# Forward pass of an LRU, an RWKV and two feed-forward blocks

A Trainium2 kernel in Tile, and a series of changes to it. Each change is traced through the code, then its result is given.

The kernel runs an LRU block, a feed-forward block, an RWKV block and a second feed-forward block over 512 tokens, with the residual kept in `x` and spilled to `xd` for the RWKV block. Most projections split float32 into a high and a low part and accumulate three matmuls per product in PSUM banks; the scalar and vector engines evacuate and transform the results. In the RWKV block `prepare` builds the scaled operands in `AR` and `BK`, `solve` inverts the within-chunk triangular systems into `LTs`, and 16 calls of `step` carry the state, eight for each half of the heads. Side work is written as generators in lanes: `background` adds credit to a lane and advances its first generator once per whole credit, so the credits fix the order in which the code issues writes and reads. Semaphores and slots follow from that order, with 21 slots for tag `b4`, eight for `bank` and three for `sq`.

## The inputs

The reference program's inputs, by name, type and shape:

~~~text
x: float32 [1, 512, 1024]
lru_norm: float32 [1, 1024]
lru_w_in: float32 [1, 1024, 2048]
lru_b_in: float32 [1, 2048]
lru_conv_w: float32 [1, 4, 1024]
lru_conv_b: float32 [1, 1024]
lru_gate_w: float32 [1, 2, 16, 64, 64]
lru_gate_b: float32 [1, 2, 16, 64]
lru_lambda: float32 [1, 1024]
lru_w_out: float32 [1, 1024, 1024]
lru_b_out: float32 [1, 1024]
rwkv_norm: float32 [1, 1024]
rwkv_mix: float32 [1, 6, 1024]
rwkv_w_rkv: float32 [1, 3, 1024, 1024]
rwkv_w0: float32 [1, 1024]
rwkv_w1: float32 [1, 1024, 64]
rwkv_w2: float32 [1, 64, 1024]
rwkv_a0: float32 [1, 1024]
rwkv_a1: float32 [1, 1024, 64]
rwkv_a2: float32 [1, 64, 1024]
rwkv_g1: float32 [1, 1024, 160]
rwkv_g2: float32 [1, 160, 1024]
rwkv_k_k: float32 [1, 1024]
rwkv_k_a: float32 [1, 1024]
rwkv_r_k: float32 [1, 16, 64]
rwkv_ln_w: float32 [1, 1024]
rwkv_ln_b: float32 [1, 1024]
rwkv_w_out: float32 [1, 1024, 1024]
ffn_norm: float32 [2, 1024]
ffn_w_up: float32 [2, 1024, 6144]
ffn_conv_w: float32 [2, 3, 3072]
ffn_conv_b: float32 [2, 3072]
ffn_w_down: float32 [2, 3072, 1024]
final_norm: float32 [1024]
~~~

## The kernel

This version passes the check below. Parts that the changes do not touch are left out, as marked.

~~~python
from contextlib import ExitStack
import concourse.bass as bass
import concourse.tile as tile
from concourse import mybir
from concourse.masks import make_identity
F32 = mybir.dt.float32
F32R = mybir.dt.float32r
AF = mybir.ActivationFunctionType
ALU = mybir.AluOpType
AX = mybir.AxisListType
PSUM = bass.MemoryType.PSUM
DRAM = bass.MemoryType.DRAM
P = 128
D = 1024
T = 512
KB = D // P
DFF = 3072
FB = DFF // P
C = 64
NC = T // C
EPS = 1e-6
GN_EPS = 64e-5
DECAY_C = 0.6065306597126334
N4 = 21
PARAMS = [
    [("lru_b_in", 16), ("lru_conv_w", 32), ("lru_conv_b", 8),
     ("lru_gate_b", 16), ("lru_lambda", 8), ("lru_b_out", 8),
     ("rwkv_norm", 8), ("rwkv_w0", 8), ("rwkv_a0", 8), ("rwkv_k_k", 8)],
    [("rwkv_mix", 48), ("rwkv_k_a", 8), ("rwkv_r_k", 8), ("rwkv_ln_w", 8),
     ("rwkv_ln_b", 8), ("ffn_norm", 16)],
    [("ffn_conv_w0", 72), ("ffn_conv_b0", 24)],
    [("ffn_conv_w1", 72), ("ffn_conv_b1", 24)],
]
class Kernel:
    def __init__(self, ctx, tc, I, out):
        self.ctx, self.tc, self.nc, self.I, self.out = ctx, tc, tc.nc, I, out
    def mm3(self, ps, w, x, start, stop):
        nc = self.nc
        wh, wl = w
        xh, xl = x
        nc.tensor.matmul(ps, wh, xh, start=start, stop=False)
        nc.tensor.matmul(ps, wh, xl, start=False, stop=False)
        nc.tensor.matmul(ps, wl, xh, start=False, stop=stop)
    def push(self, task, lane=0):
        self.tasks[lane].append(task)
    def background(self, n, lane=0):
        tasks = self.tasks[lane]
        self.due[lane] += n
        while self.due[lane] >= 1:
            self.due[lane] -= 1
            while tasks and next(tasks[0], None) is None:
                tasks.pop(0)
    def drain(self):
        for lane, tasks in enumerate(self.tasks):
            while tasks:
                self.background(1, lane)
    def bank(self, name="ps"):
        return self.psum.tile([P, 512], F32, tag="bank", name=name, bufs=8)
    def b4(self, dt, shape, name):
        return self.xsp.tile([P] + list(shape), dt, tag="b4", name=name, bufs=N4)
    def pair(self, name):
        t = self.b4(F32R, (2, T), name)
        return t[:, 0], t[:, 1]
    def split(self, src, hi, lo, dve=False):
        (self.nc.vector.tensor_copy if dve else self.nc.scalar.copy)(hi, src)
        self.nc.vector.tensor_tensor(lo, src, hi.bitcast(F32), ALU.subtract)
    def plan_weights(self):
        I = self.I
        plan = []
        def add(w, r0, c0, k=2):
            plan.append((w[r0 : r0 + k * P, c0 : c0 + D // k].rearrange("(k p) c -> p k c", p=P), k))
        def full(w, groups, rows=8):
            for g in groups:
                for k in range(0, rows, 2):
                    add(w, k * P, g * 512)
        def ffn(l):
            up, dn = I["ffn_w_up"][l], I["ffn_w_down"][l]
            def gu(third):
                for sub in range(2):
                    for half in range(2):
                        for k in range(0, 8, 2):
                            add(up, k * P, half * DFF + third * 1024 + sub * 512)
            def dd(third):
                for g in range(2):
                    for k in range(0, 8, 2):
                        add(dn, third * 1024 + k * P, g * 512)
            gu(0)
            gu(1)
            dd(0)
            gu(2)
            dd(1)
            dd(2)
        full(I["lru_w_in"][0], [2, 3, 0, 1])
        full(I["lru_w_out"][0], [0, 1])
        ffn(0)
        for i in (1, 0):
            full(I["rwkv_w_rkv"][0, i], [0, 1])
        for g in range(4):
            for k in range(0, 8, 4):
                add(I["rwkv_w_rkv"][0, 2], k * P, g * 256, 4)
        for h in range(2):
            for g in range(4):
                add(I["rwkv_w_out"][0], h * 512, g * 256, 4)
        ffn(1)
        self.plan = plan
        self.loaded, self.splitted = {}, {}
        self.n_load = self.n_split = self.n_used = 0
    def weights_load(self, upto):
        while self.n_load < min(upto, len(self.plan)):
            i = self.n_load
# ... lines 111 to 114 left out
            self.n_load += 1
    def weights_split(self, upto):
        while self.n_split < min(upto, len(self.plan)):
            i = self.n_split
# ... lines 119 to 126 left out
    def next_weights(self):
# ... lines 128 to 130 left out
        self.n_used += 1
        return self.splitted.pop(i)
    def project_gen(self, xs, evac, nob=4, kb=8, kc=2, join=2):
        pss = [self.bank(f"acc{o}") for o in range(nob)]
        n = kb // kc
        for cs in [[c] for c in range(n - join)] + [list(range(max(n - join, 0), n))]:
            ws = [self.next_weights() for _ in cs]
            for o in range(nob):
                for c, (wh, wl) in zip(cs, ws):
                    for k in range(kc):
                        kk = c * kc + k
                        self.mm3(pss[o], (wh[:, k, o * P : (o + 1) * P], wl[:, k, o * P : (o + 1) * P]),
                                 xs[kk], kk == 0, kk == kb - 1)
                        if k % 2:
                            if kk == kb - 1:
                                evac(o, pss[o])
                            last = o == nob - 1 and k == kc - 1 and c == cs[-1]
                            half = len(cs) == 2 and 2 * o + 2 == nob and k == kc - 1 and c == cs[-1]
                            yield c + 1 if last else c if half else 0
    def project(self, *args, after=None, rate=2, rate1=0, **kw):
        for c in self.project_gen(*args, **kw):
            self.background(rate)
            self.background(rate1, 1)
            if c and after:
                after(c - 1)
    def setup(self):
        self.tasks, self.due = ([], [], []), [0, 0, 0]
        nc, tc, ctx = self.nc, self.tc, self.ctx
        self.const = ctx.enter_context(tc.tile_pool(name="const", bufs=1))
        self.psum = ctx.enter_context(tc.tile_pool(name="psum", bufs=1, space=PSUM))
        self.xsp = ctx.enter_context(tc.tile_pool(name="xsp", bufs=1))
        dram = ctx.enter_context(tc.tile_pool(name="dram", bufs=1, space=DRAM))
        self.xd = dram.tile([P, KB, T], F32, name="xd")
        self.tgd = dram.tile([160, T], F32, name="tgd")
        c = self.const
        self.x = c.tile([P, KB, T], F32, name="x")
        self.ident = c.tile([P, P], F32, name="ident")
        make_identity(nc, self.ident)
        self.inv_d = c.tile([P, 1], F32, name="inv_d")
        nc.vector.memset(self.inv_d, 1.0 / D)
        half = lambda i: slice(i * 64, i * 64 + 64)
        self.masks = ms = [c.tile([P, 2, C], F32, name=f"mask{q}") for q in range(2)]
        for q in range(2):
            nc.gpsimd.memset(ms[q], 1.0)
            for e in range(2):
                for z in range(2):
                    m = ms[q][half(e), z, :]
                    nc.gpsimd.affine_select(m, m, [[1, C]], ALU.is_gt if z != q else ALU.is_ge, 0.0, base=0, channel_multiplier=-1)
        self.mhalf = c.tile([P, 1], F32, name="mhalf")
        nc.vector.memset(self.mhalf, -0.5)
        self.pv = c.tile([P, 4 * P], F32, name="pv")
        self.col = {}
        for g, group in enumerate(PARAMS):
            r = 0
            for name, n in group:
                self.col[name] = g * P + r
                r += n
    def load_params(self):
        nc, I = self.nc, self.I
        raw = self.xsp.tile([P, 4, P], F32, tag="sq", name="pvraw", bufs=3)
# ... lines 191 to 207 left out
    def params_rest(self):
# ... lines 209 to 212 left out
        self.om = self.const.tile([P, 48], F32, name="om")
        self.oka = self.const.tile([P, 8], F32, name="oka")
        self.nkk = self.const.tile([P, 8], F32, name="nkk")
# ... lines 216 to 219 left out
    def vec(self, name, i, n=1):
        c = self.col[name] + i
        return self.pv[:, c : c + n]
    def norm_begin(self):
        self.sqacc = self.xsp.tile([P, T], F32, tag="sq", name="sqacc", bufs=3)
    def norm_block(self, cb, gain, room=None):
        nc = self.nc
        xb = self.x[:, cb, :]
        hi, lo = room or self.pair(f"xs{cb}")
        nc.scalar.mul(hi, xb, gain)
        nc.vector.scalar_tensor_tensor(lo, xb, gain, hi.bitcast(F32), ALU.mult, ALU.subtract)
        if cb == 0:
            nc.scalar.activation(self.sqacc, xb, AF.Square)
        else:
            sq = self.xsp.tile([P, T], F32, tag="sq", name="sq", bufs=3)
            nc.scalar.activation(sq, xb, AF.Square)
            nc.vector.tensor_tensor(self.sqacc, self.sqacc, sq, ALU.add)
        return hi, lo
    def norm_end(self):
# ... lines 239 to 242 left out
        ms = self.xsp.tile([P, 4], F32, tag="ms", name="ms", bufs=2)
        nc.vector.tensor_scalar(ms, ps[:, :4], EPS, None, ALU.add)
        return self.inverse_root(ms)
    def inverse_root(self, ms):
        nc = self.nc
        rs = self.xsp.tile([P, 4], F32, tag="rs", name="rs", bufs=2)
# ... lines 249 to 252 left out
        rb = self.xsp.tile([P, T], F32, tag="sq", name="rb", bufs=3)
        nc.scalar.copy(rb, pb)
        return rb
    def load_x(self):
# ... lines 257 to 259 left out
        ln = self.const.tile([P, 8], F32, name="ln")
        lnr = self.const.tile([8, P], F32, name="lnr")
# ... lines 262 to 270 left out
        self.ssq = self.const.tile([P, 4, 4], F32, name="ssq4")
# ... lines 272 to 281 left out
        def squares(i):
            for b in range(4):
                sq = self.xsp.tile([P, 256], F32, tag="sq", name="sqin", bufs=3)
                self.tc.keep_in_program_order(nc.scalar.activation(sq, xin[i][:, b, :], AF.Square, accum_out=self.ssq[:, b, i : i + 1]))
        return xs, block, squares
    def lru(self):
        nc, tc, I = self.nc, self.tc, self.I
        xs, block, squares = self.load_x()
        with tc.tile_pool(name="lru", bufs=1) as pool:
            def t(tag, bufs, dt=F32, n=T):
                return pool.tile([P, n], dt, tag=tag, name=tag, bufs=bufs)
# ... lines 293 to 297 left out
            gh = pool.tile([P, 2, 8, P], F32R, name="gh")
            gl = pool.tile([P, 2, 8, P], F32R, name="gl")
            nsp, sp, hsp, cb2, nb = (pool.tile([P, 8], F32, name=n) for n in ("nsp8", "sp8", "hsp8", "cb2", "nb"))
            graws = []
            def gate_weights():
                lam = self.vec("lru_lambda", 0, 8)
                y, s, s2 = (pool.tile([P, 8], F32, name=n) for n in ("spy", "sps", "sps2"))
                nc.scalar.activation(y, lam, AF.Abs)
                nc.scalar.activation(y, y, AF.Exp, scale=-1.0)
                nc.vector.tensor_scalar(s, y, 2.0, None, ALU.add)
                nc.vector.reciprocal(s, s)
                nc.vector.tensor_tensor(s, s, y, ALU.mult)
                nc.vector.tensor_tensor(s2, s, s, ALU.mult)
                nc.vector.memset(sp, 1.0 / 17)
                yield 1
                for j in range(7, -1, -1):
                    nc.vector.tensor_tensor(sp, sp, s2, ALU.mult)
                    nc.vector.tensor_scalar(sp, sp, 1.0 / (2 * j + 1), None, ALU.add)
                yield 1
                nc.vector.tensor_tensor(sp, sp, s, ALU.mult)
                nc.vector.tensor_scalar(sp, sp, 16.0, None, ALU.mult)
                nc.vector.tensor_scalar(s, lam, -8.0, 0.0, ALU.mult, ALU.max)
                nc.vector.tensor_tensor(sp, sp, s, ALU.add)
                nc.vector.tensor_scalar(nsp, sp, -1.0, None, ALU.mult)
                nc.vector.tensor_scalar(hsp, sp, 0.5, None, ALU.mult)
                bu = self.vec("lru_b_in", 8, 8)
                nc.vector.tensor_tensor(cb2, self.vec("lru_conv_w", 0, 8), self.vec("lru_conv_w", 8, 8), ALU.add)
                for j in range(2, 4):
                    nc.vector.tensor_tensor(cb2, cb2, self.vec("lru_conv_w", 8 * j, 8), ALU.add)
                nc.vector.tensor_tensor(cb2, cb2, bu, ALU.mult)
                nc.vector.tensor_tensor(cb2, cb2, self.vec("lru_conv_b", 0, 8), ALU.add)
                nc.vector.tensor_scalar(nb, bu, -1.0, None, ALU.mult)
                yield 1
                yield from self.params_rest()
                for g in range(2):
                    graws.append(self.b4(F32, (8, P), "graw"))
                    nc.gpsimd.memset(graws[g], 0.0)
                    for e in range(2):
                        src = I["lru_gate_w"][0, g].rearrange("(b e) c d -> e c b d", e=2)[e]
                        nc.sync.dma_start(graws[g][e * 64 : (e + 1) * 64, :, e * 64 : (e + 1) * 64], src)
                    yield 1
                for g in range(2):
                    self.split(graws[g], gh[:, g], gl[:, g])
                    yield 1
            st, us, rbs = {}, {}, []
            def first(c):
# ... lines 344 to 351 left out
                elif c == 2:
                    ms = self.xsp.tile([P, 4], F32, tag="ms", name="ms", bufs=2)
# ... lines 354 to 400 left out
            def gated(bs):
# ... lines 402 to 404 left out
                for b in bs:
# ... lines 406 to 409 left out
                    else:
                        ox = pool.tile([P, 2, T], F32R, tag="out", name="out", bufs=4)
# ... lines 412 to 425 left out
            def fin(b, ps):
                xb = self.x[:, b, :]
                nc.vector.scalar_tensor_tensor(xb, ps, self.vec("lru_b_out", b), xb, ALU.add, ALU.add)
                xs2[b] = self.norm_block(b, self.vec("ffn_norm", b))
# ... lines 430 to 432 left out
    def ffn(self, l, xs, finish, after=None):
        nc, tc = self.nc, self.tc
        last = l == 1
        with tc.tile_pool(name=f"ffn{l}", bufs=1) as pool:
            def t(tag, bufs, dt=F32, n=T):
                return pool.tile([P, n], dt, tag=tag, name=tag, bufs=bufs)
            rbs = []
            gpads = [pool.tile([P, T + 2], F32, name=f"gpad{i}") for i in range(2)]
# ... lines 441 to 443 left out
            if last:
                xtok = pool.tile([P, 4, D], F32, name="xtok")
# ... lines 446 to 458 left out
            def gate_up(third):
                hid = []
                for sub in range(2):
# ... lines 462 to 473 left out
                    def up(o, ps):
# ... lines 475 to 479 left out
                        else:
                            hx = pool.tile([P, 2, T], F32R, tag="hid", name="hid", bufs=12)
# ... lines 482 to 530 left out
    def lora_weights(self):
        nc, I = self.nc, self.I
        self.lora = {}
        def rows(name):
            return I[name][0].rearrange("(k p) c -> p k c", p=P)
# ... lines 536 to 544 left out
        for key, v in (("wa0", self.om), ("wa1", mix)):
# ... lines 546 to 552 left out
            yield 1
        g = self.b4(F32, (KB, P), "graw")
        nc.sync.dma_start(g, rows("rwkv_g1")[:, :, 0:P])
        t = self.b4(F32, (KB, 64), "lt")
        scaled(t[:, :, 0:32], gg2, self.om, 5, 32)
        scaled(t[:, :, 32:64], gg2, mix, 5, 32)
        s = self.b4(F32R, (2, KB, 64), "g2")
        self.split(t, s[:, 0], s[:, 1])
        self.lora["g2"] = (s[:, 0], s[:, 1])
        yield 1
        for key, v in (("g0", self.om), ("g1", mix)):
            t = self.b4(F32, (KB, P), "lt")
            scaled(t, g, v, 5, P)
            yield 1
            hi, lo = self.b4(F32R, (KB, P), key), self.b4(F32R, (KB, P), key)
            self.split(t, hi, lo)
            self.lora[key] = (hi, lo)
            yield 1
    def rwkv(self):
        nc, tc = self.nc, self.tc
        x = self.x
        with tc.tile_pool(name="rbig", bufs=1) as big:
            PC = big.tile([P, KB, NC], F32, name="PC")
            selk = big.tile([P, KB, 8], F32, name="selk")
            early = [big.tile([P, 2, 2, T], F32R, tag=f"LT{i}", name=f"early{i}", bufs=1) for i in range(2)]
            again = lambda name, *shape, dt=F32: big.tile([P] + list(shape), dt, tag=name, name=name, bufs=1)
            self.LT, self.big = lambda i: again(f"LT{i}", 32, C), big
            with tc.tile_pool(name="rl", bufs=1) as pool:
                AR, BK = ([again(f"{part}{i}", 4, 4, 4 * C) for i in range(2)] for part in ("AR", "BK"))
                mk, mr = self.rwkv_lora_k(pool, AR, BK, early)
            LTs = {}
            with tc.tile_pool(name="rk", bufs=1) as pool:
                mv = self.rwkv_krv(pool, mk, mr, AR, BK, PC, selk, LTs)
            with tc.tile_pool(name="rch", bufs=1) as pool:
                return self.rwkv_chunks(pool, mv, AR, BK, PC, selk, LTs, again)
    def mix(self, i, cb, at=None, late=False, dve=False):
        nc, h = self.nc, self.x
        mt = self.xsp.tile([P, T], F32, tag="sq", name="mt", bufs=3)
        v = self.om[:, i * 8 + cb : i * 8 + cb + 1]
        if dve:
            nc.vector.tensor_scalar(mt, h[:, cb, :], v, None, ALU.mult)
        else:
            m = nc.scalar.mul(mt, h[:, cb, :], v)
            if late:
# ... lines 597 to 599 left out
        self.split(mt, hi, lo, dve)
        return hi, lo
    def mixes(self, i, out):
        for cb in range(len(out), KB):
            out.append(self.mix(i, cb, late=True, dve=i == 0))
            yield 1
    @staticmethod
    def inner(t, b):
        return t[b // 4][:, b % 4, :, C : 3 * C].rearrange("p c (q t) -> p c q t", t=C)
    @staticmethod
    def outer(t, b):
        return t[b // 4][:, b % 4].rearrange("p c (q t) -> p c q t", t=C)[:, :, 0::3, :]
    @staticmethod
    def bytok(t):
        return t.rearrange("p (c q t) -> p c q t", q=2, t=C)
    def rwkv_lora(self, xs):
        nc = self.nc
        self.drain()
        L = self.lora
        w = lambda key, cb: (L[key][0][:, cb, :], L[key][1][:, cb, :])
        ps = {}
        self.mk, rbs = [], []
        def first(*keys):
            for key in keys:
                ps[key] = self.bank("l" + key)
            for cb in range(KB):
                for key in keys:
                    self.mm3(ps[key][0:64] if key == "g2" else ps[key], w(key, cb), xs[cb], cb == 0, cb == KB - 1)
                if cb == 3 and not rbs:
                    rbs.append(self.norm_end())
        def mixes(n):
            for cb in range(len(self.mk), n):
                nc.vector.scalar_tensor_tensor(self.x[:, cb, :], self.x[:, cb, :], self.vec("rwkv_norm", cb), rbs[0], ALU.mult, ALU.mult)
                self.mk.append(self.mix(1, cb))
        first("wa0", "wa1")
        mixes(4)
        first("g0", "g1")
        mixes(7)
        first("g2")
        rb = rbs[0]
        self.first = ps, rb
    def rwkv_lora_k(self, pool, AR, BK, early):
        nc, I = self.nc, self.I
        (ps, rb), mk = self.first, self.mk
        def shifted(cur, old, name):
            f = pool.tile([P, T], F32, tag="lf", name=name, bufs=2)
            g = pool.tile([P, T + 1], F32, tag="lo", name=name, bufs=1)
# ... lines 647 to 651 left out
        tw, ta = pool.tile([P, T], F32R, name="tw"), pool.tile([P, T], F32R, name="ta")
# ... lines 653 to 660 left out
        def gate():
# ... lines 662 to 665 left out
            f2 = pool.tile([P, T], F32, tag="lf", name="lf2", bufs=2)[0:64]
            f3 = pool.tile([P, T + 1], F32, tag="lo", name="lf3", bufs=1)[0:32]
# ... lines 668 to 674 left out
        def second():
            keep = pool.tile([P, 2, C], F32, name="keep")
# ... lines 677 to 691 left out
            for b in range(KB):
# ... lines 693 to 696 left out
                sg = pool.tile([P, T], F32, tag="sg", name="sg", bufs=2)
# ... lines 698 to 716 left out
        self.drain()
        return mk, mr
    def rwkv_krv(self, pool, mk, mr, AR, BK, PC, selk, LTs):
        nc = self.nc
        def t(tag, bufs):
            return pool.tile([P, T], F32, tag=tag, name=tag, bufs=bufs)
        sel = pool.tile([P, 4, 8], F32, name="sel")
        nkk = pool.tile([P, KB, 8], F32, name="nkk")
        for m in (sel, selk, nkk):
            nc.gpsimd.memset(m, 0.0)
        for e in range(2):
            hb = slice(e * 64, e * 64 + 64)
            for b in range(4):
                nc.gpsimd.memset(sel[hb, b, 2 * b + e : 2 * b + e + 1], 1.0)
            for b in range(KB):
                c = 2 * (b % 4) + e
                nc.gpsimd.tensor_copy(selk[hb, b, c : c + 1], self.vec("rwkv_r_k", b)[hb])
                nc.gpsimd.tensor_copy(nkk[hb, b, c : c + 1], self.nkk[hb, b : b + 1])
        back = self.b4(F32, (KB, P), "back")
        for b in range(KB):
            psb = self.bank("back")
            nc.tensor.transpose(psb[0:8, 0:P], nkk[:, b, :], self.ident)
            nc.scalar.copy(back[0:8, b, :], psb[0:8, 0:P])
        ppads = [pool.tile([P, NC, C + 1], F32, name=f"ppad{i}") for i in range(2)]
        for pp in ppads:
            nc.vector.memset(pp[:, :, 0:1], 1.0)
        bytok = self.bytok
        def prepare(g):
            ssq = self.bank("ssq")
            for j in range(4):
                b = g * 4 + j
                pad = ppads[b % 2]
                pp = pad.rearrange("p (c q) t -> p c q t", q=2)
                Lc, rr, a, ko = self.inner(AR, b), self.outer(AR, b), self.inner(BK, b), self.outer(BK, b)
                sq, pinv, fac, kp = t("tmp", 2), t("pinv", 2), t("fac", 1), t("kp", 1)
                nc.scalar.activation(bytok(pinv), Lc, AF.Exp, scale=DECAY_C)
                nc.scalar.activation(bytok(sq), ko, AF.Square, scale=self.vec("rwkv_k_k", b))
                if g == 0:
                    nc.vector.tensor_scalar(bytok(fac), a, self.vec("rwkv_k_a", b), self.oka[:, b : b + 1], ALU.mult, ALU.add)
                else:
                    nc.scalar.activation(bytok(fac), a, AF.Identity, bias=self.oka[:, b : b + 1], scale=self.vec("rwkv_k_a", b))
                nc.scalar.activation(pp[:, :, :, 1:], Lc, AF.Exp, scale=-DECAY_C)
                yield 1
                nc.tensor.matmul(ssq[0:8, :], sel[:, j, :], sq, start=j == 0, stop=j == 3)
                nc.vector.tensor_tensor(bytok(kp), ko, bytok(pinv), ALU.mult)
                nc.vector.scalar_tensor_tensor(a, a, self.vec("rwkv_k_k", b), bytok(kp), ALU.mult, ALU.mult)
                yield 1
                (nc.scalar.copy if g else nc.vector.tensor_copy)(rr, pp[:, :, :, 1:])
                nc.vector.tensor_tensor(Lc, ko, pp[:, :, :, 0:C], ALU.mult)
                nc.vector.tensor_tensor(ko, bytok(kp), bytok(fac), ALU.mult)
                nc.scalar.copy(PC[:, b, :], pad[:, :, C])
                yield 1
            ss = t("tmp", 2)[0:8]
            nc.scalar.copy(ss, ssq[0:8])
            yield 1
            pt = self.bank("sst")
            for c in range(4):
                nc.tensor.transpose(pt[:, c * 8 : c * 8 + 8], ss[:, c * P : (c + 1) * P], self.ident[0:8, 0:8])
            n8 = pool.tile([P, 32], F32, tag="n8", name="n8", bufs=1)
            nc.vector.tensor_scalar(n8, pt[:, 0:32], 1e-24, None, ALU.max)
            nc.vector.reciprocal(n8, n8)
            yield 1
            pr = self.bank("rec")
            for c in range(4):
                nc.tensor.transpose(pr[0:8, c * P : (c + 1) * P], n8[:, c * 8 : c * 8 + 8], self.ident)
            rec = self.b4(F32, (T,), "rec")[0:8]
            nc.scalar.copy(rec, pr[0:8])
            yield 1
            for j in range(4):
                b = g * 4 + j
                Lc = self.inner(AR, b)
                pb = self.bank("knb")
                nc.tensor.matmul(pb, back[0:8, b, :], rec, start=True, stop=True)
                nc.vector.tensor_tensor(Lc, Lc, bytok(pb), ALU.mult)
                if j % 2:
                    yield 1
        def ev_r(b, ps):
            rr = self.outer(AR, b)
            nc.vector.tensor_tensor(rr, bytok(ps), rr, ALU.mult)
        def trail(i, out, first):
            gen = self.mixes(i, out)
            return lambda c: [next(gen, None) for _ in range(first if c == 0 else 2)]
        self.push(prepare(0))
        mv = []
        self.project(mk, lambda o, ps: nc.scalar.copy(self.outer(BK, 4 + o), bytok(ps)), after=trail(0, mr, 4), rate=1.4)
        self.push(prepare(1))
        self.push(self.solve(0, AR, BK, LTs), 1)
        self.project(mr, lambda o, ps: ev_r(o, ps), rate=1.2, rate1=1.2)
        self.project(mr, lambda o, ps: ev_r(4 + o, ps), after=trail(2, mv, 2), rate=1.2, rate1=1.4)
        self.tasks[0].extend(self.tasks[1])
        self.tasks[1].clear()
        return mv
    def project_tokens(self, xs, evac):
        nc = self.nc
        pss = [self.bank(f"acc{o}").rearrange("p (e n) -> p e n", e=2) for o in range(2)]
        for c in range(2):
            wh, wl = self.next_weights()
            for b in range(4):
                s = slice(b * P, (b + 1) * P)
                ps = pss[b // 2][:, b % 2, :]
                for k in range(4):
                    kk = c * 4 + k
                    hh, hl = xs[kk]
                    nc.tensor.matmul(ps, hh[:, s], wh[:, k, :], start=kk + b % 2 == 0, stop=False)
                    nc.tensor.matmul(ps, hl[:, s], wh[:, k, :], start=False, stop=False)
                    nc.tensor.matmul(ps, hh[:, s], wl[:, k, :], start=False, stop=kk == 7 and b % 2 == 1)
                    if k % 2:
                        if kk == 7 and b % 2:
                            evac(b // 2, pss[b // 2])
                        yield 1
    def solve(self, H, AR, BK, LTs):
        nc = self.nc
        half = lambda i: slice(i * 64, i * 64 + 64)
        O = self.b4(F32, (32, 32), "O")
        if H:
            v = self.big.tile([P, 2, 32, 32], F32, tag="LT1", name="DA", bufs=1)
            D0, A = v[:, 0], v[:, 1]
        else:
            D0 = self.b4(F32, (32, 32), "D0")
        by = lambda t, c, h: t.rearrange("p (c i h) t -> p c i h t", c=4, h=2)[:, c : c + 2, :, h, :]
        for c in range(0, 4, 2):
            for h in range(2):
                pv = self.bank("aab").rearrange("p (c i t) -> p c i t", c=2, t=C)
                for i in range(8):
                    for q in range(2):
                        w = slice((1 + q) * C, (2 + q) * C)
                        o = (half(h), i % 4, c + i // 4, w)
                        nc.tensor.matmul(pv[half(1 - q), i // 4, i % 4, :], BK[H][o], AR[H][o], start=True, stop=True, tile_position=(h * 64, 64 - q * 64))
                    if i % 4 == 3:
                        yield 1
                nc.scalar.copy(by(D0, c, h), pv[:, :, :, 0:32])
                for e in range(2):
                    lo, hi = slice(e * 64, e * 64 + 32), slice(e * 64 + 32, e * 64 + 64)
                    nc.scalar.copy(by(D0, c, h)[hi], pv[hi, :, :, 32:64])
                    nc.scalar.copy(by(O, c, h)[lo], pv[lo, :, :, 32:64])
                yield 1
        if not H:
            A = self.b4(F32, (32, 32), "A")
        nc.vector.transpose(A, D0.rearrange("p u t -> p t u"))
        tmp = D0.rearrange("p u t -> p (u t)")
        X = self.b4(F32, (32, 32), "X")
        nc.gpsimd.memset(X, 1.0)
        nc.gpsimd.affine_select(X, X, [[1, 32], [-1, 32]], ALU.is_equal, 0.0, base=0, channel_multiplier=0)
        for s in range(31):
            n, j = 31 - s, s + 1
            w = tmp[:, s % 2 * 512 : s % 2 * 512 + n * j].rearrange("p (n j) -> p n j", j=j)
            nc.vector.tensor_tensor(w, A[:, s + 1 :, s : s + 1].to_broadcast([P, n, j]),
                                    X[:, s : s + 1, 0:j].to_broadcast([P, n, j]), ALU.mult)
            nc.vector.tensor_tensor(X[:, s + 1 :, 0:j], X[:, s + 1 :, 0:j], w, ALU.add)
            yield 1
        LT = LTs[H] = self.LT(H)
        nc.vector.transpose(LT[:, :, 0:32].rearrange("p u t -> p t u"), X)
        xn = self.b4(F32, (32, 32), "XN")
        nc.vector.transpose(xn.rearrange("p u s -> p s u"), X.rearrange("p t s -> p s t"))
        yield 1
        for q in range(2):
            hi = slice(q * 64 + 32, q * 64 + 64)
            nc.scalar.copy(LT[hi, :, 32:64], LT[hi, :, 0:32])
            nc.gpsimd.memset(LT[hi, :, 0:32], 0.0)
        yield 1
        m1 = self.b4(F32, (32, 32), "M1")
        for q in range(2):
            lo, hi = slice(q * 64, q * 64 + 32), slice(q * 64 + 32, q * 64 + 64)
            for g in range(2):
                us = slice(g * 16, g * 16 + 16)
                pv = self.bank("m1p").rearrange("p (u s) -> p u s", s=32)
                for u in range(16):
                    nc.tensor.matmul(pv[hi, u, :], O[lo, g * 16 + u, :], xn[lo, g * 16 + u, :], start=True, stop=True,
                                     tile_position=(q * 64, q * 64 + 32))
                nc.scalar.copy(m1[hi, us, :], pv[hi])
                yield 1
        for q in range(2):
# ... lines 889 to 897 left out
    def rwkv_chunks(self, pool, mv, AR, BK, PC, selk, LTs, again):
        nc, I = self.nc, self.I
        V = self.x.rearrange("p k t -> p (k t)").rearrange("p (c n) -> p c n", c=4)
        half = lambda i: slice(i * 64, i * 64 + 64)
        states = [pool.tile([P, 4, P], F32, name=f"state{i}") for i in range(2)]
# ... lines 903 to 907 left out
        bons = [pool.tile([P, 4, 8], F32, name=f"bon{i}") for i in range(2)]
        def tokens(g):
            n = g * 256
            return self.project_tokens(mv, lambda e, ps: nc.scalar.copy(V[:, 2 * e : 2 * e + 2, n : n + 256], ps))
        def load_lnw(H):
            t = pool.tile([P, 8, C], F32, tag="lnw", name="lnw", bufs=1)
            nc.sync.dma_start(t.rearrange("p b i -> p (b i)"), I["rwkv_ln_w"][0, H * 512 : H * 512 + 512].unsqueeze(0).to_broadcast([P, 512]))
            lnws.append(t)
        def where(n):
            H, c = n // NC, n % NC
            return H, c, c // 2, c % 2
        def prep_begin(n):
            M, tu = self.b4(F32, (2, 4, P), "M"), self.b4(F32, (2, 4, P), "tu")
            sets[n] = (M, tu[:, 0], tu[:, 1])
        def prep_s(n, h):
            H, c, c2, q = where(n)
            M = sets[n][0]
            ch = slice(q * P, (q + 1) * P)
            ps = four(self.bank("s"))
            for i in range(4):
                nc.tensor.matmul(ps[:, i, :], BK[H][half(h), i, c2, ch], AR[H][half(h), i, c2, ch], start=True, stop=True,
                                 tile_position=(h * 64, 0))
            mask = self.masks[q].rearrange("p z t -> p (z t)").unsqueeze(1).to_broadcast([P, 4, P])
            nc.vector.tensor_tensor(M[:, h], ps, mask, ALU.mult)
        def prep_t(n):
# ... lines 933 to 936 left out
            for i in range(4):
                nc.tensor.transpose(pt[:, i, :], BK[H][:, i, c2, ch], self.ident)
            nc.scalar.copy(tok, pt)
            nc.scalar.copy(uv[half(q)], V[half(q), c2, H * 512 : H * 512 + 512].rearrange("p (i t) -> p i t", t=P))
        def fill(i):
            for lane in range(3):
                self.background(self.fills[lane][i], lane)
        def step(n):
            H, c, c2, q = where(n)
# ... lines 946 to 955 left out
            if c:
                for i in range(4):
                    nc.tensor.matmul(pe[:, i, :], AR[H][:, i, c2, ch], S[:, i, :], start=False, stop=i == 3)
            e1 = pool.tile([P, 4, P], F32, tag="e1", name="e1", bufs=2)
            nc.scalar.copy(e1, pe)
            if more:
                prep_begin(n + 1)
# ... lines 963 to 965 left out
            for i in range(4):
                for h in range(2):
                    nc.tensor.matmul(pu[bh, i, half(h)], LTs[H][bh, c2 * 8 + i * 2 + h, :], e1[bh, i, half(h)], start=True, stop=True,
                                     tile_position=(64 - q * 64, 64 - q * 64))
            nc.scalar.copy(uv[bh], pu[bh])
# ... lines 971 to 991 left out
            if q == 0:
                ytok[H, c2] = pool.tile([P, 4, P], F32, tag="ytok", name="ytok", bufs=3)
            nc.vector.tensor_tensor(ytok[H, c2][kh], py[kh], e1[kh], ALU.add)
            fill(2)
        def tail(H, c2):
            y = ytok[H, c2].rearrange("p b (h i) -> p (b h) i", h=2)
            wide = lambda ap: ap.unsqueeze(2).to_broadcast([P, 8, C])
            sm = lambda name: self.xsp.tile([P, 8, C], F32, tag="sq", name=name, bufs=3)
            mu, var = (pool.tile([P, 8], F32, tag=k, name=k, bufs=2) for k in ("mu", "var"))
# ... lines 1001 to 1025 left out
        def bonus(H):
            pn = self.bank("bon")
            for i in range(4):
                b = H * 4 + i
                pr = self.xsp.tile([P, T], F32, tag="sq", name="pr", bufs=3)
                nc.vector.tensor_tensor(self.bytok(pr), self.outer(AR, b), self.outer(BK, b), ALU.mult)
                yield 1
                nc.tensor.matmul(pn[0:8, :], selk[:, b, :], pr, start=i == 0, stop=i == 3)
            bt = self.xsp.tile([P, T], F32, tag="sq", name="bt", bufs=3)
            nc.scalar.copy(bt[0:8, :], pn[0:8, :])
            yield 1
            pt = self.bank("bont")
            for c in range(4):
                nc.tensor.transpose(pt[:, c * 8 : c * 8 + 8], bt[0:8, c * P : (c + 1) * P], self.ident[0:8, 0:8])
            nc.scalar.copy(bons[H], pt[:, 0:32].rearrange("p (c h) -> p c h", h=8))
            yield 1
        def gate_weights():
            tg, tg2, w, w2 = (self.b4(F32, (n,), "g2raw") for n in (T, T, D, D))
            nc.sync.dma_start(tg, self.tgd[0:P, :])
            nc.sync.dma_start(w, I["rwkv_g2"][0, 0:P])
            for e in range(2):
                r = slice(e * 32, e * 32 + 32)
                nc.sync.dma_start(tg2[r], self.tgd[P:160, :])
                nc.sync.dma_start(w2[r], I["rwkv_g2"][0, P:160])
            for _ in range(6):
                yield 1
            tgs = self.pair("tgs")
            self.split(tg, *tgs)
            yield 1
            ts = self.b4(F32R, (T,), "tgs2")[0:64]
            nc.scalar.copy(ts, tg2[0:64])
            nc.vector.tensor_tensor(ts[32:64], tg2[32:64], ts[32:64].bitcast(F32), ALU.subtract)
            g2.extend([tgs, ts])
            yield 1
            for raw, rows in ((w, P), (w2, 64)):
                hi, lo = self.b4(F32R, (D,), "g2h"), self.b4(F32R, (D,), "g2l")
                self.split(raw[0:rows], hi[0:rows], lo[0:rows])
                g2.append((hi, lo))
                yield 1
        def gate_mm(b):
# ... lines 1066 to 1070 left out
            nc.tensor.matmul(ps, bl[0:32, s], ts[0:32, :], start=False, stop=True)
            return ps
        def gate_mul(b, ps):
            yb = self.xsp.tile([P, T], F32, tag="sq", name="yg", bufs=3)
            nc.vector.tensor_tensor(yb.rearrange("p (c t) -> p c t", c=4), y[:, b], ps.rearrange("p (c t) -> p c t", c=4), ALU.mult)
            if b % 4 == 0:
                yv.append(again(f"BK{b // 4}", 4, 2, T, dt=F32R))
            ys[b] = yv[-1][:, b % 4, 0], yv[-1][:, b % 4, 1]
            self.split(yb, *ys[b])
        def first_half():
            for b in range(4):
                gate_mul(b, gate_mm(b))
                yield 1
            nc.sync.dma_start(xr, self.xd)
            xs = [ys[b] for b in range(4)]
            def ev(b, ps):
                nc.vector.tensor_tensor(xr[:, b, :], xr[:, b, :], ps, ALU.add)
            for g in range(4):
                yield from self.project_gen(xs, lambda o, ps: ev(g * 2 + o, ps), 2, 4, 4)
        N = 2 * NC
        load_lnw(0)
        for g in range(2):
            if g:
                self.push(self.solve(1, AR, BK, LTs), 2)
            for i, _ in enumerate(tokens(g)):
                self.background(0.6)
                self.background(1, 2)
                if g == 0 and i == 8:
                    prep_begin(0)
                    prep_s(0, 0)
                    prep_s(0, 1)
        prep_t(0)
        for g in range(2, 4):
            self.push(tokens(g), 1)
        while self.tasks[0]:
            self.background(1)
            self.background(0.8, 1)
            self.background(1, 2)
        self.push(bonus(0))
        self.push(bonus(1))
        self.push(gate_weights())
        self.fills = (1, 1, 1), (1, 1, 1.5), (1.5, 1.5, 1.5)
        tails = []
        for n in range(N):
            while n == NC - 1 and self.tasks[1]:
                self.background(1, 1)
            if n == NC:
                self.drain()
                self.fills = (1, 1, 1), (1, 0, 1), (0, 0, 0)
            if n == NC + 1:
                load_lnw(1)
            step(n)
# ... lines 1123 to 1130 left out
            if n == NC:
                self.push(first_half(), 1)
        gp = [gate_mm(b) for b in range(4, 8)]
        self.background(6, 1)
        for _ in tails.pop():
            pass
# ... lines 1137 to 1141 left out
        def fin(b, ps):
            nc.vector.tensor_tensor(self.x[:, b, :], xr[:, b, :], ps, ALU.add)
            xs[b] = self.norm_block(b, self.vec("ffn_norm", 8 + b))
        yb = [ys[4 + b] for b in range(4)]
        for g in range(4):
            self.project(yb, lambda o, ps: fin(g * 2 + o, ps), 2, 4, 4)
        return xs
    def run(self):
        nc = self.nc
        self.setup()
        self.plan_weights()
        xs = self.lru()
        hs = []
        def spill(b, t):
            nc.sync.dma_start(self.xd[:, b, :], self.x[:, b, :])
            if b < 4:
                w = t("hid", 12, F32R, 2 * T)
                room = w[:, 0:T], w[:, T:]
            else:
                tag, n = (("ge", 5), ("ge", 5), ("cv", 2), ("un", 2))[b - 4]
                room = t(tag, n, F32R), t(tag, n, F32R)
            hs.append(self.norm_block(b, self.vec("rwkv_norm", b), room))
        self.ffn(0, xs, spill, lambda: self.rwkv_lora(hs))
        xs = self.rwkv()
        fgs = []
        def finish(b, g, xt, pool):
            if not fgs:
                fgs.append(pool.tile([P, D], F32, name="fg"))
                nc.gpsimd.dma_start(fgs[0], self.I["final_norm"].unsqueeze(0).to_broadcast([P, D]))
                fgs.append(pool.tile([P, 4, 4], F32, name="fss"))
            fg, ss = fgs[0], fgs[1][:, b]
            half = lambda t, i: t[:, i * 512 : (i + 1) * 512]
            sq = self.xsp.tile([P, T], F32, tag="sq", name="fsq", bufs=3)
            nc.scalar.activation(sq, half(xt, g), AF.Square, accum_out=ss[:, g : g + 1])
            if g == 0:
                return
            nc.vector.tensor_tensor(ss[:, 2:3], ss[:, 0:1], ss[:, 1:2], ALU.add)
            nc.vector.tensor_scalar(ss[:, 2:3], ss[:, 2:3], 1.0 / D, EPS, ALU.mult, ALU.add)
            nc.gpsimd.tensor_tensor(ss[:, 3:4], ss[:, 2:3], self.mhalf, ALU.pow)
            for i in range(2):
                nc.vector.scalar_tensor_tensor(half(xt, i), half(xt, i), ss[:, 3:4], half(fg, i), ALU.mult, ALU.mult)
                (nc.scalar if i else nc.sync).dma_start(half(self.out[0, b * P : (b + 1) * P, :], i), half(xt, i))
        self.ffn(1, xs, finish)
def hybrid_kernel(tc, I, out):
    with ExitStack() as ctx:
        Kernel(ctx, tc, I, out).run()
_INS = ["x", "lru_norm", "lru_w_in", "lru_b_in", "lru_conv_w", "lru_conv_b", "lru_gate_w", "lru_gate_b", "lru_lambda",
        "lru_w_out", "lru_b_out", "rwkv_norm", "rwkv_mix", "rwkv_w_rkv", "rwkv_w0", "rwkv_w1", "rwkv_w2", "rwkv_a0",
        "rwkv_a1", "rwkv_a2", "rwkv_g1", "rwkv_g2", "rwkv_k_k", "rwkv_k_a", "rwkv_r_k", "rwkv_ln_w", "rwkv_ln_b",
        "rwkv_w_out", "ffn_norm", "ffn_w_up", "ffn_conv_w", "ffn_conv_b", "ffn_w_down", "final_norm"]
def kernel(**inputs):
# ... lines 1193 to 1197 left out
    for name in _INS:
        a = _np.ascontiguousarray(inputs[name])
        arrays[f"in_{name}_dram"] = a
        aps[name] = nc.dram_tensor(f"in_{name}_dram", a.shape, mybir.dt.from_np(a.dtype), kind="ExternalInput").ap()
    out = nc.dram_tensor("out_0_dram", (1, T, D), F32, kind="ExternalOutput").ap()
    with tile.TileContext(nc) as tc:
        hybrid_kernel(tc, aps, out)
    r = _run(nc, [arrays], core_ids=[0])
    return r.results[0]["out_0_dram"]
~~~

## The check

Each version is built for the chip and then run in the instruction-level simulator with its race detector on. The run must end, and the outputs must be finite and agree with the reference within bounds. A version can fail by a data race (a PSUM bank conflict among them), a semaphore race, a deadlock, NaN or inf, wrong values, a read of memory that it has not written, or a refusal by the build. The simulator fills memory that was never written with NaN and refuses most reads of bytes that still belong to an earlier tile. Tile gives a tile its slot at its first write; tiles of one tag take their slots in the order in which the code first writes them, while other ready work may be reordered; a deadlock over slots is found when the kernel is built.

## Change 1, to the kernel above

~~~diff
--- before.py
+++ after.py
@@ -32,8 +32,8 @@
     [("ffn_conv_w1", 72), ("ffn_conv_b1", 24)],
 ]
 class Kernel:
-    def __init__(self, ctx, tc, I, out):
-        self.ctx, self.tc, self.nc, self.I, self.out = ctx, tc, tc.nc, I, out
+    def __init__(self, ctx, tc, I, out, upto=None):
+        self.ctx, self.tc, self.nc, self.I, self.out, self.upto = ctx, tc, tc.nc, I, out, upto
     def mm3(self, ps, w, x, start, stop):
         nc = self.nc
         wh, wl = w
@@ -154,7 +154,7 @@
             if c and after:
                 after(c - 1)
     def setup(self):
-        self.tasks, self.due = ([], [], []), [0, 0, 0]
+        self.tasks, self.due = ([], []), [0, 0]
         nc, tc, ctx = self.nc, self.tc, self.ctx
         self.const = ctx.enter_context(tc.tile_pool(name="const", bufs=1))
         self.psum = ctx.enter_context(tc.tile_pool(name="psum", bufs=1, space=PSUM))
@@ -576,7 +576,7 @@
             selk = big.tile([P, KB, 8], F32, name="selk")
             early = [big.tile([P, 2, 2, T], F32R, tag=f"LT{i}", name=f"early{i}", bufs=1) for i in range(2)]
             again = lambda name, *shape, dt=F32: big.tile([P] + list(shape), dt, tag=name, name=name, bufs=1)
-            self.LT, self.big = lambda i: again(f"LT{i}", 32, C), big
+            self.LT = lambda i: again(f"LT{i}", 32, C)
             with tc.tile_pool(name="rl", bufs=1) as pool:
                 AR, BK = ([again(f"{part}{i}", 4, 4, 4 * C) for i in range(2)] for part in ("AR", "BK"))
                 mk, mr = self.rwkv_lora_k(pool, AR, BK, early)
@@ -828,11 +828,7 @@
         nc = self.nc
         half = lambda i: slice(i * 64, i * 64 + 64)
         O = self.b4(F32, (32, 32), "O")
-        if H:
-            v = self.big.tile([P, 2, 32, 32], F32, tag="LT1", name="DA", bufs=1)
-            D0, A = v[:, 0], v[:, 1]
-        else:
-            D0 = self.b4(F32, (32, 32), "D0")
+        D0 = self.b4(F32, (32, 32), "D0")
         by = lambda t, c, h: t.rearrange("p (c i h) t -> p c i h t", c=4, h=2)[:, c : c + 2, :, h, :]
         for c in range(0, 4, 2):
             for h in range(2):
@@ -848,10 +844,9 @@
                 for e in range(2):
                     lo, hi = slice(e * 64, e * 64 + 32), slice(e * 64 + 32, e * 64 + 64)
                     nc.scalar.copy(by(D0, c, h)[hi], pv[hi, :, :, 32:64])
-                    nc.scalar.copy(by(O, c, h)[lo], pv[lo, :, :, 32:64])
-                yield 1
-        if not H:
-            A = self.b4(F32, (32, 32), "A")
+                    nc.vector.tensor_copy(by(O, c, h)[lo], pv[lo, :, :, 32:64])
+                yield 1
+        A = self.b4(F32, (32, 32), "A")
         nc.vector.transpose(A, D0.rearrange("p u t -> p t u"))
         tmp = D0.rearrange("p u t -> p (u t)")
         X = self.b4(F32, (32, 32), "X")
@@ -939,7 +934,7 @@
             nc.scalar.copy(tok, pt)
             nc.scalar.copy(uv[half(q)], V[half(q), c2, H * 512 : H * 512 + 512].rearrange("p (i t) -> p i t", t=P))
         def fill(i):
-            for lane in range(3):
+            for lane in range(2):
                 self.background(self.fills[lane][i], lane)
         def step(n):
             H, c, c2, q = where(n)
@@ -1090,11 +1085,8 @@
         N = 2 * NC
         load_lnw(0)
         for g in range(2):
-            if g:
-                self.push(self.solve(1, AR, BK, LTs), 2)
             for i, _ in enumerate(tokens(g)):
                 self.background(0.6)
-                self.background(1, 2)
                 if g == 0 and i == 8:
                     prep_begin(0)
                     prep_s(0, 0)
@@ -1105,18 +1097,18 @@
         while self.tasks[0]:
             self.background(1)
             self.background(0.8, 1)
-            self.background(1, 2)
         self.push(bonus(0))
+        self.push(self.solve(1, AR, BK, LTs))
         self.push(bonus(1))
         self.push(gate_weights())
-        self.fills = (1, 1, 1), (1, 1, 1.5), (1.5, 1.5, 1.5)
+        self.fills = (3, 3, 3), (1, 1, 1.5)
         tails = []
         for n in range(N):
             while n == NC - 1 and self.tasks[1]:
                 self.background(1, 1)
             if n == NC:
                 self.drain()
-                self.fills = (1, 1, 1), (1, 0, 1), (0, 0, 0)
+                self.fills = (1, 1, 1), (1, 0, 1)
             if n == NC + 1:
                 load_lnw(1)
             step(n)
@@ -1146,11 +1138,15 @@
         for g in range(4):
             self.project(yb, lambda o, ps: fin(g * 2 + o, ps), 2, 4, 4)
         return xs
+    def dump(self):
+        self.nc.sync.dma_start(self.out, self.x)
     def run(self):
         nc = self.nc
         self.setup()
         self.plan_weights()
         xs = self.lru()
+        if self.upto == "lru":
+            return self.dump()
         hs = []
         def spill(b, t):
             nc.sync.dma_start(self.xd[:, b, :], self.x[:, b, :])
@@ -1162,7 +1158,11 @@
                 room = t(tag, n, F32R), t(tag, n, F32R)
             hs.append(self.norm_block(b, self.vec("rwkv_norm", b), room))
         self.ffn(0, xs, spill, lambda: self.rwkv_lora(hs))
+        if self.upto == "ffn0":
+            return self.dump()
         xs = self.rwkv()
+        if self.upto == "rwkv":
+            return self.dump()
         fgs = []
         def finish(b, g, xt, pool):
             if not fgs:
@@ -1182,9 +1182,9 @@
                 nc.vector.scalar_tensor_tensor(half(xt, i), half(xt, i), ss[:, 3:4], half(fg, i), ALU.mult, ALU.mult)
                 (nc.scalar if i else nc.sync).dma_start(half(self.out[0, b * P : (b + 1) * P, :], i), half(xt, i))
         self.ffn(1, xs, finish)
-def hybrid_kernel(tc, I, out):
+def hybrid_kernel(tc, I, out, upto=None):
     with ExitStack() as ctx:
-        Kernel(ctx, tc, I, out).run()
+        Kernel(ctx, tc, I, out, upto).run()
 _INS = ["x", "lru_norm", "lru_w_in", "lru_b_in", "lru_conv_w", "lru_conv_b", "lru_gate_w", "lru_gate_b", "lru_lambda",
         "lru_w_out", "lru_b_out", "rwkv_norm", "rwkv_mix", "rwkv_w_rkv", "rwkv_w0", "rwkv_w1", "rwkv_w2", "rwkv_a0",
         "rwkv_a1", "rwkv_a2", "rwkv_g1", "rwkv_g2", "rwkv_k_k", "rwkv_k_a", "rwkv_r_k", "rwkv_ln_w", "rwkv_ln_b",
~~~

The second-half `solve(1)` moves from its own lane into lane 0 between `bonus(0)` and `bonus(1)`, takes `D0` and `A` from `b4`, copies `O` on the vector engine, and optional `upto` dumps are added. Two things are to be checked: whether the 21 `b4` slots hold `solve(1)`'s tiles beside everything live during the steps, and whether `LTs[1]` is complete before `step(NC)` reads it.

During the first eight steps the printed `b4` users are these. `mv` is eight pairs, read by `tokens(2)` and `tokens(3)` in lane 1. `M` and `tu` are two tiles per step, four while `prep_begin(n + 1)` overlaps step `n`. `solve(1)` holds `O`, `D0`, `A` and `X` through its 31-trip loop, then drops `D0` and `A` and holds `O`, `xn` and `m1`. That is 8 + 4 + 4 = 16. `gate_weights` stands behind `solve(1)` in the same lane and peaks at seven: `w2`, `tgs`, `ts` and four `g2h`/`g2l` tiles, so 8 + 4 + 7 = 19. Both sums fit 21 slots.

`step` reads `LTs[H]` with `H` equal to `n // NC`, so `LTs[1]` is first read in `step(8)`. Before that call, `if n == NC:` runs `self.drain()`, which advances lane 0 until it is empty; `solve(1)` and `bonus(1)` are then fully issued.

`bonus(0)` needs six advances, and the first two fills of `step(0)` give 3 + 3. `ytok[0, 0]` is completed only in `step(1)`, so `bons[0]` is written before its tail. `upto` stays `None`.

Verdict: it passes the check.

Result: the version passed the check.

## Change 2, on top of change 1

~~~diff
--- before.py
+++ after.py
@@ -743,29 +743,11 @@
         bytok = self.bytok
         def prepare(g):
             ssq = self.bank("ssq")
-            for j in range(4):
-                b = g * 4 + j
-                pad = ppads[b % 2]
-                pp = pad.rearrange("p (c q) t -> p c q t", q=2)
-                Lc, rr, a, ko = self.inner(AR, b), self.outer(AR, b), self.inner(BK, b), self.outer(BK, b)
-                sq, pinv, fac, kp = t("tmp", 2), t("pinv", 2), t("fac", 1), t("kp", 1)
-                nc.scalar.activation(bytok(pinv), Lc, AF.Exp, scale=DECAY_C)
-                nc.scalar.activation(bytok(sq), ko, AF.Square, scale=self.vec("rwkv_k_k", b))
-                if g == 0:
-                    nc.vector.tensor_scalar(bytok(fac), a, self.vec("rwkv_k_a", b), self.oka[:, b : b + 1], ALU.mult, ALU.add)
-                else:
-                    nc.scalar.activation(bytok(fac), a, AF.Identity, bias=self.oka[:, b : b + 1], scale=self.vec("rwkv_k_a", b))
-                nc.scalar.activation(pp[:, :, :, 1:], Lc, AF.Exp, scale=-DECAY_C)
-                yield 1
-                nc.tensor.matmul(ssq[0:8, :], sel[:, j, :], sq, start=j == 0, stop=j == 3)
-                nc.vector.tensor_tensor(bytok(kp), ko, bytok(pinv), ALU.mult)
-                nc.vector.scalar_tensor_tensor(a, a, self.vec("rwkv_k_k", b), bytok(kp), ALU.mult, ALU.mult)
-                yield 1
-                (nc.scalar.copy if g else nc.vector.tensor_copy)(rr, pp[:, :, :, 1:])
-                nc.vector.tensor_tensor(Lc, ko, pp[:, :, :, 0:C], ALU.mult)
-                nc.vector.tensor_tensor(ko, bytok(kp), bytok(fac), ALU.mult)
-                nc.scalar.copy(PC[:, b, :], pad[:, :, C])
-                yield 1
+            for b in range(4):
+                sq = t("tmp", 2)
+                nc.scalar.activation(bytok(sq), self.outer(BK, g * 4 + b), AF.Square, scale=self.vec("rwkv_k_k", g * 4 + b))
+                yield 1
+                nc.tensor.matmul(ssq[0:8, :], sel[:, b, :], sq, start=b == 0, stop=b == 3)
             ss = t("tmp", 2)[0:8]
             nc.scalar.copy(ss, ssq[0:8])
             yield 1
@@ -781,15 +763,30 @@
                 nc.tensor.transpose(pr[0:8, c * P : (c + 1) * P], n8[:, c * 8 : c * 8 + 8], self.ident)
             rec = self.b4(F32, (T,), "rec")[0:8]
             nc.scalar.copy(rec, pr[0:8])
-            yield 1
             for j in range(4):
                 b = g * 4 + j
-                Lc = self.inner(AR, b)
+                pad = ppads[b % 2]
+                pp = pad.rearrange("p (c q) t -> p c q t", q=2)
+                Lc, rr, a, ko = self.inner(AR, b), self.outer(AR, b), self.inner(BK, b), self.outer(BK, b)
+                pinv, fac, kp, kk = t("pinv", 2), t("fac", 1), t("kp", 1), t("tmp", 2)
+                nc.scalar.activation(bytok(pinv), Lc, AF.Exp, scale=DECAY_C)
+                if g == 0:
+                    nc.vector.tensor_scalar(bytok(fac), a, self.vec("rwkv_k_a", b), self.oka[:, b : b + 1], ALU.mult, ALU.add)
+                else:
+                    nc.scalar.activation(bytok(fac), a, AF.Identity, bias=self.oka[:, b : b + 1], scale=self.vec("rwkv_k_a", b))
+                nc.scalar.activation(pp[:, :, :, 1:], Lc, AF.Exp, scale=-DECAY_C)
+                yield 1
                 pb = self.bank("knb")
                 nc.tensor.matmul(pb, back[0:8, b, :], rec, start=True, stop=True)
-                nc.vector.tensor_tensor(Lc, Lc, bytok(pb), ALU.mult)
-                if j % 2:
-                    yield 1
+                (nc.scalar.copy if g else nc.vector.tensor_copy)(rr, pp[:, :, :, 1:])
+                nc.vector.tensor_tensor(bytok(kp), ko, bytok(pinv), ALU.mult)
+                nc.vector.scalar_tensor_tensor(a, a, self.vec("rwkv_k_k", b), bytok(kp), ALU.mult, ALU.mult)
+                yield 1
+                nc.vector.tensor_tensor(bytok(kk), ko, bytok(pb), ALU.mult)
+                nc.vector.tensor_tensor(ko, bytok(kp), bytok(fac), ALU.mult)
+                nc.vector.tensor_tensor(Lc, bytok(kk), pp[:, :, :, 0:C], ALU.mult)
+                nc.scalar.copy(PC[:, b, :], pad[:, :, C])
+                yield 1
         def ev_r(b, ps):
             rr = self.outer(AR, b)
             nc.vector.tensor_tensor(rr, bytok(ps), rr, ALU.mult)
@@ -798,11 +795,11 @@
             return lambda c: [next(gen, None) for _ in range(first if c == 0 else 2)]
         self.push(prepare(0))
         mv = []
-        self.project(mk, lambda o, ps: nc.scalar.copy(self.outer(BK, 4 + o), bytok(ps)), after=trail(0, mr, 4), rate=1.4)
+        self.project(mk, lambda o, ps: nc.scalar.copy(self.outer(BK, 4 + o), bytok(ps)), after=trail(0, mr, 4), rate=1)
         self.push(prepare(1))
         self.push(self.solve(0, AR, BK, LTs), 1)
-        self.project(mr, lambda o, ps: ev_r(o, ps), rate=1.2, rate1=1.2)
-        self.project(mr, lambda o, ps: ev_r(4 + o, ps), after=trail(2, mv, 2), rate=1.2, rate1=1.4)
+        self.project(mr, lambda o, ps: ev_r(o, ps), rate=1.2, rate1=1.6)
+        self.project(mr, lambda o, ps: ev_r(4 + o, ps), after=trail(2, mv, 2), rate=1.2, rate1=1.8)
         self.tasks[0].extend(self.tasks[1])
         self.tasks[1].clear()
         return mv
@@ -848,13 +845,13 @@
                 yield 1
         A = self.b4(F32, (32, 32), "A")
         nc.vector.transpose(A, D0.rearrange("p u t -> p t u"))
-        tmp = D0.rearrange("p u t -> p (u t)")
         X = self.b4(F32, (32, 32), "X")
         nc.gpsimd.memset(X, 1.0)
         nc.gpsimd.affine_select(X, X, [[1, 32], [-1, 32]], ALU.is_equal, 0.0, base=0, channel_multiplier=0)
         for s in range(31):
             n, j = 31 - s, s + 1
-            w = tmp[:, s % 2 * 512 : s % 2 * 512 + n * j].rearrange("p (n j) -> p n j", j=j)
+            tmp = self.xsp.tile([P, T], F32, tag="sq", name="tmp", bufs=3)
+            w = tmp[:, : n * j].rearrange("p (n j) -> p n j", j=j)
             nc.vector.tensor_tensor(w, A[:, s + 1 :, s : s + 1].to_broadcast([P, n, j]),
                                     X[:, s : s + 1, 0:j].to_broadcast([P, n, j]), ALU.mult)
             nc.vector.tensor_tensor(X[:, s + 1 :, 0:j], X[:, s + 1 :, 0:j], w, ALU.add)
~~~

The change reorders `prepare` so the key norms come before the per-block decay work, gives `solve` a `tmp` from the `sq` tag, and alters the `project` rates. Two things are to be checked: whether the three-slot `sq` ring serves `tmp` beside its other users without a circular wait, and whether `prepare(0)` has issued its last writes to `AR[0]` and `BK[0]` before `solve(0)` reads them.

In `solve`, `tmp` is first written by the product into `w` and last read by the add that follows, before the `yield`. Beside `tmp` they need only `A` and `X`. The largest `n * j` is 16 × 16 = 256 of 512 columns. Beside `solve(0)`, `mix` also writes and splits its `mt` within one call, so in code order each `sq` tile is closed before the next one opens.

`prepare` now yields 4 + 1 + 1 + 4 × 3 = 18 times. Block 3 gets `a` in the 17th advance and its final `Lc` in the 18th. `project(mk, ...)` yields 16 times at `rate=1`, which is 16 advances. On the first yield of `project(mr, ...)` lane 0 receives 1.2 and, with a carried fraction below 0.8, makes just the 17th; then lane 1 receives 1.6 and `solve(0)` makes its first.

That advance multiplies `BK[H][o]` by `AR[H][o]` for `i` from 0 to 3, block 3 included. `inner(AR, 3)` is still the raw decay exponent. `a` already carries `exp(DECAY_C * Lc)` through `kp`, and the factor from `pp` that cancels it is missing. The 31-trip substitution multiplies these oversized entries until `tmp` leaves the finite range.

Verdict: it produces NaN or inf.

Result: the version produced NaN or inf.

~~~text
NonfiniteError: tmp_5258 has 24 nonfinite elements, 0.09765625%
~~~

## Change 3, on top of change 1

This one passes the check and is taken as given; later changes start from it.

~~~diff
--- before.py
+++ after.py
@@ -798,10 +798,10 @@
             return lambda c: [next(gen, None) for _ in range(first if c == 0 else 2)]
         self.push(prepare(0))
         mv = []
-        self.project(mk, lambda o, ps: nc.scalar.copy(self.outer(BK, 4 + o), bytok(ps)), after=trail(0, mr, 4), rate=1.4)
+        self.project(mk, lambda o, ps: nc.scalar.copy(self.outer(BK, 4 + o), bytok(ps)), after=trail(0, mr, 4), rate=1.2)
         self.push(prepare(1))
         self.push(self.solve(0, AR, BK, LTs), 1)
-        self.project(mr, lambda o, ps: ev_r(o, ps), rate=1.2, rate1=1.2)
+        self.project(mr, lambda o, ps: ev_r(o, ps), rate=1.2, rate1=0.8)
         self.project(mr, lambda o, ps: ev_r(4 + o, ps), after=trail(2, mv, 2), rate=1.2, rate1=1.4)
         self.tasks[0].extend(self.tasks[1])
         self.tasks[1].clear()
@@ -848,13 +848,13 @@
                 yield 1
         A = self.b4(F32, (32, 32), "A")
         nc.vector.transpose(A, D0.rearrange("p u t -> p t u"))
-        tmp = D0.rearrange("p u t -> p (u t)")
         X = self.b4(F32, (32, 32), "X")
         nc.gpsimd.memset(X, 1.0)
         nc.gpsimd.affine_select(X, X, [[1, 32], [-1, 32]], ALU.is_equal, 0.0, base=0, channel_multiplier=0)
         for s in range(31):
             n, j = 31 - s, s + 1
-            w = tmp[:, s % 2 * 512 : s % 2 * 512 + n * j].rearrange("p (n j) -> p n j", j=j)
+            tmp = self.xsp.tile([P, T], F32, tag="sq", name="tmp", bufs=3)
+            w = tmp[:, : n * j].rearrange("p (n j) -> p n j", j=j)
             nc.vector.tensor_tensor(w, A[:, s + 1 :, s : s + 1].to_broadcast([P, n, j]),
                                     X[:, s : s + 1, 0:j].to_broadcast([P, n, j]), ALU.mult)
             nc.vector.tensor_tensor(X[:, s + 1 :, 0:j], X[:, s + 1 :, 0:j], w, ALU.add)
~~~

## Change 4, on top of change 3

~~~diff
--- before.py
+++ after.py
@@ -743,29 +743,11 @@
         bytok = self.bytok
         def prepare(g):
             ssq = self.bank("ssq")
-            for j in range(4):
-                b = g * 4 + j
-                pad = ppads[b % 2]
-                pp = pad.rearrange("p (c q) t -> p c q t", q=2)
-                Lc, rr, a, ko = self.inner(AR, b), self.outer(AR, b), self.inner(BK, b), self.outer(BK, b)
-                sq, pinv, fac, kp = t("tmp", 2), t("pinv", 2), t("fac", 1), t("kp", 1)
-                nc.scalar.activation(bytok(pinv), Lc, AF.Exp, scale=DECAY_C)
-                nc.scalar.activation(bytok(sq), ko, AF.Square, scale=self.vec("rwkv_k_k", b))
-                if g == 0:
-                    nc.vector.tensor_scalar(bytok(fac), a, self.vec("rwkv_k_a", b), self.oka[:, b : b + 1], ALU.mult, ALU.add)
-                else:
-                    nc.scalar.activation(bytok(fac), a, AF.Identity, bias=self.oka[:, b : b + 1], scale=self.vec("rwkv_k_a", b))
-                nc.scalar.activation(pp[:, :, :, 1:], Lc, AF.Exp, scale=-DECAY_C)
-                yield 1
-                nc.tensor.matmul(ssq[0:8, :], sel[:, j, :], sq, start=j == 0, stop=j == 3)
-                nc.vector.tensor_tensor(bytok(kp), ko, bytok(pinv), ALU.mult)
-                nc.vector.scalar_tensor_tensor(a, a, self.vec("rwkv_k_k", b), bytok(kp), ALU.mult, ALU.mult)
-                yield 1
-                (nc.scalar.copy if g else nc.vector.tensor_copy)(rr, pp[:, :, :, 1:])
-                nc.vector.tensor_tensor(Lc, ko, pp[:, :, :, 0:C], ALU.mult)
-                nc.vector.tensor_tensor(ko, bytok(kp), bytok(fac), ALU.mult)
-                nc.scalar.copy(PC[:, b, :], pad[:, :, C])
-                yield 1
+            for b in range(4):
+                sq = t("tmp", 2)
+                nc.scalar.activation(bytok(sq), self.outer(BK, g * 4 + b), AF.Square, scale=self.vec("rwkv_k_k", g * 4 + b))
+                yield 1
+                nc.tensor.matmul(ssq[0:8, :], sel[:, b, :], sq, start=b == 0, stop=b == 3)
             ss = t("tmp", 2)[0:8]
             nc.scalar.copy(ss, ssq[0:8])
             yield 1
@@ -781,15 +763,30 @@
                 nc.tensor.transpose(pr[0:8, c * P : (c + 1) * P], n8[:, c * 8 : c * 8 + 8], self.ident)
             rec = self.b4(F32, (T,), "rec")[0:8]
             nc.scalar.copy(rec, pr[0:8])
-            yield 1
             for j in range(4):
                 b = g * 4 + j
-                Lc = self.inner(AR, b)
+                pad = ppads[b % 2]
+                pp = pad.rearrange("p (c q) t -> p c q t", q=2)
+                Lc, rr, a, ko = self.inner(AR, b), self.outer(AR, b), self.inner(BK, b), self.outer(BK, b)
+                pinv, fac, kp, kk = t("pinv", 2), t("fac", 1), t("kp", 1), t("tmp", 2)
+                nc.scalar.activation(bytok(pinv), Lc, AF.Exp, scale=DECAY_C)
+                if g == 0:
+                    nc.vector.tensor_scalar(bytok(fac), a, self.vec("rwkv_k_a", b), self.oka[:, b : b + 1], ALU.mult, ALU.add)
+                else:
+                    nc.scalar.activation(bytok(fac), a, AF.Identity, bias=self.oka[:, b : b + 1], scale=self.vec("rwkv_k_a", b))
+                nc.scalar.activation(pp[:, :, :, 1:], Lc, AF.Exp, scale=-DECAY_C)
+                yield 1
                 pb = self.bank("knb")
                 nc.tensor.matmul(pb, back[0:8, b, :], rec, start=True, stop=True)
-                nc.vector.tensor_tensor(Lc, Lc, bytok(pb), ALU.mult)
-                if j % 2:
-                    yield 1
+                (nc.scalar.copy if g else nc.vector.tensor_copy)(rr, pp[:, :, :, 1:])
+                nc.vector.tensor_tensor(bytok(kp), ko, bytok(pinv), ALU.mult)
+                nc.vector.scalar_tensor_tensor(a, a, self.vec("rwkv_k_k", b), bytok(kp), ALU.mult, ALU.mult)
+                yield 1
+                nc.vector.tensor_tensor(bytok(kk), ko, bytok(pb), ALU.mult)
+                nc.vector.tensor_tensor(ko, bytok(kp), bytok(fac), ALU.mult)
+                nc.vector.tensor_tensor(Lc, bytok(kk), pp[:, :, :, 0:C], ALU.mult)
+                nc.scalar.copy(PC[:, b, :], pad[:, :, C])
+                yield 1
         def ev_r(b, ps):
             rr = self.outer(AR, b)
             nc.vector.tensor_tensor(rr, bytok(ps), rr, ALU.mult)
@@ -798,11 +795,11 @@
             return lambda c: [next(gen, None) for _ in range(first if c == 0 else 2)]
         self.push(prepare(0))
         mv = []
-        self.project(mk, lambda o, ps: nc.scalar.copy(self.outer(BK, 4 + o), bytok(ps)), after=trail(0, mr, 4), rate=1.2)
+        self.project(mk, lambda o, ps: nc.scalar.copy(self.outer(BK, 4 + o), bytok(ps)), after=trail(0, mr, 4), rate=1)
         self.push(prepare(1))
         self.push(self.solve(0, AR, BK, LTs), 1)
-        self.project(mr, lambda o, ps: ev_r(o, ps), rate=1.2, rate1=0.8)
-        self.project(mr, lambda o, ps: ev_r(4 + o, ps), after=trail(2, mv, 2), rate=1.2, rate1=1.4)
+        self.project(mr, lambda o, ps: ev_r(o, ps), rate=1.2, rate1=2.4)
+        self.project(mr, lambda o, ps: ev_r(4 + o, ps), after=trail(2, mv, 2), rate=1.2, rate1=2.4)
         self.tasks[0].extend(self.tasks[1])
         self.tasks[1].clear()
         return mv
~~~

The change reorders `prepare` so the norms are computed before the per-block decay and key products, lowers the first `project` rate to 1, and raises both `rate1` values to 2.4. Two things are to be checked: whether all of `prepare(0)`'s writes to `AR[0]` and `BK[0]` precede `solve(0)`'s matmuls on them, and whether `prepare(1)` fills `outer(AR, 4 + o)` before `ev_r` multiplies it.

`prepare` yields four times for the squares, once after `ss`, once after the reciprocal and three times for each of four blocks: 18. Block 3's `a` is written in the 17th advance, its final `ko` and `Lc` in the 18th. `project(mk, ...)` yields 16 times at `rate=1`, so 16 advances are made when `solve(0)` is pushed. The first yield of `project(mr, ...)` adds 1.2 to lane 0, with a carried fraction below 0.8 just the 17th advance, and then 2.4 to lane 1, two advances of `solve(0)`.

Those two issue the matmuls for `i` from 0 to 7 at `c` and `h` zero. Block 3 is read at the first two chunk pairs while `inner(AR, 3)` still holds the decay exponent. Its partner `a` contains `exp(DECAY_C * Lc)`, and the cancelling factor from `pp` arrives only in the 18th advance. The entries of `A` are oversized, and repeated rounds of multiply and add drive `tmp` out of the finite range.

`ev_r(4 + o)` is in order. By the end of the first `mr` project lane 0 has 16 + 19.2 credits, so `prepare(1)` has made 17 advances, and its last `rr` is written in the 17th.

Verdict: it produces NaN or inf.

Result: the version produced NaN or inf.

~~~text
NonfiniteError: tmp_5209 has 48 nonfinite elements, 0.1953125%
~~~
